# A change to a kernel

A Trainium2 kernel in Tile. Each change is traced through the code before it is run; then its result is given, and at the end why.

## The inputs

From the reference program:

~~~python
D_MODEL = 1024
BATCH = 1
SEQ = 1024
DEPTH = 1
D_MIX = D_MODEL
ATT_HEADS = 8
ATT_KV_HEADS = 2
ATT_HEAD_DIM = D_MIX // 16
ATT_WIDTH = ATT_HEADS * ATT_HEAD_DIM
ATT_KV_WIDTH = ATT_KV_HEADS * ATT_HEAD_DIM
WINDOW = 128
MLSTM_HEADS = 4
MLSTM_WIDTH = D_MIX - ATT_WIDTH
MLSTM_HEAD_DIM = MLSTM_WIDTH // MLSTM_HEADS
MLSTM_CHUNK = 64
QK_CONV_WIDTH = 4
IN_COLS = ATT_WIDTH + 2 * ATT_KV_WIDTH + 4 * MLSTM_WIDTH + 2 * MLSTM_HEADS
X_HEADS = 4
X_HEAD_DIM = D_MODEL // X_HEADS
MEM_LEN = 256
D_FF = 2816
FFN_CONV_WIDTH = 3
RMS_EPS = 1e-6
NEG_BIG = -1e30
kernel_name = 'hybrid_swa_mlstm_convffn_block'
_drawn_inputs = setup_inputs
def setup_inputs(seed: int = 0) -> dict:
    key = jax.random.key(seed)
    ks = jax.random.split(key, 22)
    f32 = jnp.float32
    def nrm(k, shape, scale):
        return jax.random.normal(k, shape, f32) * scale
    def gain(k, shape):
        return 1.0 + 0.02 * jax.random.normal(k, shape, f32)
    L = DEPTH
    f_bias = jnp.linspace(3.0, 6.0, MLSTM_HEADS, dtype=f32)
    return {
        'x': nrm(ks[0], (BATCH, SEQ, D_MODEL), 1.0),
        'mem': nrm(ks[1], (BATCH, MEM_LEN, D_MODEL), 1.0),
        'norm_mix_g': gain(ks[2], (L, D_MODEL)),
        'w_in': nrm(ks[3], (L, D_MODEL, IN_COLS), D_MODEL ** -0.5),
        'b_gate_if': jnp.concatenate(
            [nrm(ks[4], (L, MLSTM_HEADS), 0.1),
             f_bias[None] + nrm(ks[5], (L, MLSTM_HEADS), 0.1)], axis=-1),
        'conv_qk_w': nrm(ks[6], (L, QK_CONV_WIDTH, 2 * MLSTM_WIDTH), QK_CONV_WIDTH ** -0.5),
        'conv_qk_b': nrm(ks[7], (L, 2 * MLSTM_WIDTH), 0.02),
        'attn_sinks': nrm(ks[8], (L, ATT_HEADS), 0.5),
        'w_out': nrm(ks[9], (L, D_MIX, D_MODEL), D_MIX ** -0.5),
        'norm_xattn_g': gain(ks[10], (L, D_MODEL)),
        'norm_mem_g': gain(ks[11], (L, D_MODEL)),
        'wq_x': nrm(ks[12], (L, D_MODEL, X_HEADS * X_HEAD_DIM), D_MODEL ** -0.5),
        'wkv_x': nrm(ks[13], (L, D_MODEL, 2 * X_HEADS * X_HEAD_DIM), D_MODEL ** -0.5),
        'wo_x': nrm(ks[14], (L, X_HEADS * X_HEAD_DIM, D_MODEL), D_MODEL ** -0.5),
        'norm_ffn_g': gain(ks[15], (L, D_MODEL)),
        'w_up': nrm(ks[16], (L, D_MODEL, 2 * D_FF), D_MODEL ** -0.5),
        'conv_ffn_w': nrm(ks[17], (L, FFN_CONV_WIDTH, D_FF), FFN_CONV_WIDTH ** -0.5),
        'conv_ffn_b': nrm(ks[18], (L, D_FF), 0.02),
        'w_down': nrm(ks[19], (L, D_FF, D_MODEL), D_FF ** -0.5),
        'norm_final_g': gain(ks[20], (D_MODEL,)),
    }
def setup_inputs(seed=0):
    import zlib
    import numpy as np
    out = dict(_drawn_inputs(seed))
    spreads = {}
    factors = {'norm_mix_g': 7.131,
     'conv_qk_b': 42.356,
     'attn_sinks': 39.88,
     'norm_xattn_g': 8.0,
     'norm_mem_g': 8.0,
     'norm_ffn_g': 10.735,
     'conv_ffn_b': 30.078,
     'norm_final_g': 25.684}
    for name, (base, spread) in spreads.items():
        noise = np.random.default_rng([zlib.crc32(name.encode()), seed]).standard_normal(out[name].shape)
        drawn = base * np.exp(spread * noise) if base else spread * noise
        out[name] = jnp.asarray(drawn.astype(out[name].dtype))
    for name, factor in factors.items():
        out[name] = (out[name] * factor).astype(out[name].dtype)
    return out
~~~

## The kernel

This version passes the check below. Parts that the changes do not touch are left out, as marked.

~~~python
from contextlib import ExitStack
import concourse.bass as bass
import concourse.tile as tile
from concourse import mybir
from concourse.masks import make_identity
from concourse._compat import with_exitstack
F32 = mybir.dt.float32
F32R = mybir.dt.float32r
AF = mybir.ActivationFunctionType
ALU = mybir.AluOpType
AX = mybir.AxisListType
PSUM = bass.MemoryType.PSUM
DRAM = bass.MemoryType.DRAM
P = 128
S = 1024
D = 1024
KT = D // P
NB = S // P
HALF = 512
NM = 256
FF = 2816
NFF = FF // P
EPS = 1e-6
AH = 8
HD = 64
MH = 4
MD = 128
XH = 4
SLOT = 1024
WSLOT = 1024
NK = NFF // 2
PIECE = {"A11": 0, "S3": 1, "A12": 2, "A22": 3, "S1": 4, "S2": 5, "S4": 6}
class Pinned:
    on = False
    def __init__(self, tc, eng):
        self.tc, self.eng, self.last = tc, eng, None
    def __getattr__(self, name):
        f = getattr(self.eng, name)
        def call(*a, **k):
            ins = f(*a, **k)
            if Pinned.on:
                self.tc.keep_in_program_order(ins)
                self.last = ins.ins
            return ins
        return call
# ... lines 46 to 51 left out
):
    nc = tc.nc
    V, A, G, T = [Pinned(tc, e) for e in (nc.vector, nc.scalar, nc.gpsimd, nc.tensor)]
    const = ctx.enter_context(tc.tile_pool(name="const", bufs=1))
    wpool = ctx.enter_context(tc.tile_pool(name="wpool", bufs=3))
    big = ctx.enter_context(tc.tile_pool(name="big", bufs=33, reuse_waits="tile"))
    scr = ctx.enter_context(tc.tile_pool(name="scr", bufs=1, space=DRAM))
    mm = ctx.enter_context(tc.tile_pool(name="mm", bufs=3, space=PSUM))
    sm = ctx.enter_context(tc.tile_pool(name="sm", bufs=5, space=PSUM))
    def slot(name, dt=F32, pool=None):
        return (pool or big).tile([P, SLOT], dt, tag="t", name=name)
    def full(name, dt=F32, pool=None):
        return slot(name, dt, pool)[:, :S]
    def ps_mm(name):
        return mm.tile([P, HALF], F32, tag="mm", name=name)
    def ps_sm(name):
        return sm.tile([P, HALF], F32, tag="sm", name=name)
    ident = const.tile([P, P], F32, name="ident")
    make_identity(nc, ident)
    ones = const.tile([P, P], F32, name="ones")
    V.memset(ones, 1.0)
    mhalf = const.tile([P, NB], F32, name="mhalf")
    V.memset(mhalf, -0.5)
    warm = const.tile([P, 1], F32, name="warm")
    A.activation(warm, ones[:, 0:1], AF.Square)
    vec = const.tile([P, 160], F32, name="vec")
    A.dma_start(vec, vectors)
    def col(i):
        return vec[:, i:i + 1]
    G_MIX, G_X, G_MEM, G_FFN, C_QK, B_QK, C_FF, B_FF = 0, 8, 16, 24, 32, 64, 72, 138
    bgate = const.tile([P, 8], F32, name="bgate")
    sink = const.tile([P, 8], F32, name="sink")
    nsink = const.tile([P, 8], F32, name="nsink")
    def small_vectors():
        nc.sync.dma_start(bgate, b_gate_if.partition_broadcast(P).rearrange("q o n -> q (o n)"))
        nc.sync.dma_start(sink, attn_sinks.partition_broadcast(P).rearrange("q o n -> q (o n)"))
    wi = [0]
    def load_w(views, width):
        wi[0] += 1
        raw = wpool.tile([P, WSLOT], F32, tag="raw", name=f"raw{wi[0]}")
        hi = wpool.tile([P, WSLOT], F32R, tag="ws", name=f"whi{wi[0]}", bufs=6)
        lo = wpool.tile([P, WSLOT], F32R, tag="ws", name=f"wlo{wi[0]}", bufs=6)
        for fn, src in views:
# ... lines 95 to 102 left out
    def w_cols(w, c0, n, k0=0, kn=KT):
        src = w[k0 * P:(k0 + kn) * P, c0:c0 + n].rearrange("(k p) c -> p k c", p=P)
        hi, lo = load_w([(lambda t: t.rearrange("p (k c) -> p k c", k=kn), src)], kn * n)
        return [t[:, :kn * n].rearrange("p (k c) -> p k c", k=kn) for t in (hi, lo)]
    def three(ps, whi, wlo, ahi, alo, first, last, wstat=True):
        if wstat:
            T.matmul(ps, lhsT=whi, rhs=ahi, start=first, stop=False)
            T.matmul(ps, lhsT=whi, rhs=alo, start=False, stop=False)
            return T.matmul(ps, lhsT=wlo, rhs=ahi, start=False, stop=last)
        else:
            T.matmul(ps, lhsT=ahi, rhs=whi, start=first, stop=False)
            T.matmul(ps, lhsT=ahi, rhs=wlo, start=False, stop=False)
            return T.matmul(ps, lhsT=alo, rhs=whi, start=False, stop=last)
# ... lines 116 to 130 left out
    def split_psum(ps, hi, lo, scale=None):
        if scale is None:
            A.copy(hi, ps)
            V.tensor_tensor(lo, ps, hi.bitcast(F32), op=ALU.subtract)
        else:
            A.activation(hi, ps, AF.Copy, scale=scale)
            V.scalar_tensor_tensor(lo, ps, scale, hi.bitcast(F32), op0=ALU.mult, op1=ALU.subtract)
    def split_full(src, name):
        hi, lo = full(name + "h", F32R), full(name + "l", F32R)
        A.copy(hi, src)
        V.tensor_tensor(lo, src, hi.bitcast(F32), op=ALU.subtract)
        return hi, lo
    def rstd_of(dst, src):
        G.tensor_scalar(dst, src, 1.0 / D, EPS, op0=ALU.mult, op1=ALU.add)
        n = dst.shape[1]
        G.tensor_tensor(dst, dst, mhalf[:, 0:1].broadcast_to([P, n]) if n > NB else mhalf[:, :n], op=ALU.pow)
    xT_d = xT.rearrange("(k p) t -> k p t", p=P)
    x1_d = scr.tile([KT, P, S], F32, name="x1_d")
    x2_d = scr.tile([S, D], F32, name="x2_d")
    pc_d = scr.tile([NFF // 2, 7, P, HALF], F32, name="pc_d")
    gate_d = scr.tile([8, S], F32, name="gate_d")
    r1 = const.tile([P, NB], F32, name="r1")
    hT = [(full(f"hh{k}", F32R), full(f"hl{k}", F32R)) for k in range(KT)]
    ssq = const.tile([P, NB], F32, name="ssq")
    xin = [[full(f"xin{hf}_{s}").rearrange("p (q t) -> p q t", q=2) for s in range(4)] for hf in range(2)]
    vraw = [full(f"vraw{s}")[:, :784].rearrange("p (k c) -> p k c", k=2) for s in range(4)]
    def load_x(hf, s):
        nc.sync.dma_start(xin[hf][s], xT_d[2 * s:2 * s + 2, :, hf * HALF:(hf + 1) * HALF].rearrange("k p t -> p k t"))
    Pinned.on = True
# ... lines 160 to 170 left out
    for _ in range(8):
# ... lines 172 to 174 left out
    def gained(hf, k):
        sl = slice(hf * HALF, (hf + 1) * HALF)
        split_psum(xin[hf][k // 2][:, k % 2, :], hT[k][0][:, sl], hT[k][1][:, sl], col(G_MIX + k))
    def squares(hf, s):
        src = xin[hf][s].rearrange("p q t -> p (q t)")
        if s == 0:
            A.activation(sqs[hf], src, AF.Square)
        else:
            t = wpool.tile([P, WSLOT], F32, tag="raw", name=f"sq1_{hf}_{s}")
            A.activation(t, src, AF.Square)
            V.tensor_tensor(sqs[hf], sqs[hf], t, op=ALU.add)
    def root_mean(hf):
        hs = slice(hf * 4, hf * 4 + 4)
        pr = ps_sm(f"pr1_{hf}")
        for i in range(4):
            for q in range(2):
                T.matmul(pr[:, i:i + 1], lhsT=sqs[hf][:, q * HALF + i * P:q * HALF + (i + 1) * P], rhs=ones[:, 0:1],
                         start=q == 0, stop=q == 1)
        V.tensor_copy(ssq[:, hs], pr[:, 0:4])
        rstd_of(r1[:, hs], ssq[:, hs])
    def root_rows(hf):
        dg = full(f"dg1_{hf}")[:, 0:HALF]
        pr = ps_sm(f"prbc{hf}")
        for i in range(4):
            sl = slice(i * P, (i + 1) * P)
            V.tensor_scalar(dg[:, sl], ident, r1[:, hf * 4 + i:hf * 4 + i + 1], None, op0=ALU.mult)
            T.matmul(pr[:, sl], lhsT=ones, rhs=dg[:, sl], start=True, stop=True)
        V.tensor_copy(rbc[:, hf * HALF:(hf + 1) * HALF], pr)
    vparts = []
    def first_weights(s):
        hi, lo = [full(f"v{q}{s}", F32R)[:, :784].rearrange("p (k c) -> p k c", k=2) for q in ("hi", "lo")]
        A.copy(hi, vraw[s])
        V.tensor_tensor(lo, vraw[s], hi.bitcast(F32), op=ALU.subtract)
        vparts.append((hi, lo))
    vs = full("vs").rearrange("p (i c) -> p i c", c=P)
    gat = const.tile([P, NB, 36], F32, name="gat")
# ... lines 211 to 213 left out
    va_last = const.tile([P, MH, 129], F32, name="va_last")
    G.memset(va_last[:, :, 128:129], 1.0)
    def value_tile(h):
        t = slot(f"va{h}")[:, :(NB - 1) * 129].rearrange("p (c d) -> p c d", c=NB - 1)
        G.memset(t[:, :, 128:129], 1.0)
        va[h] = [t[:, c, :] for c in range(NB - 1)] + [va_last[:, h, :]]
# ... lines 220 to 222 left out
    def first_values(hf, s):
        for k in (2 * s, 2 * s + 1):
            if k == KT - 1:
                root_mean(hf)
            whi, wlo = vparts[s]
            for i in range(4):
                if k == 0:
                    pvg[hf][i] = (ps_mm if hf == 0 and i < 3 else ps_sm)(f"pvg{hf}_{i}")
                sl = slice((hf * 4 + i) * P, (hf * 4 + i + 1) * P)
                three(pvg[hf][i][:, 0:392], whi[:, k % 2, :], wlo[:, k % 2, :], hT[k][0][:, sl], hT[k][1][:, sl],
                      k == 0, k == KT - 1, wstat=False)
    def keep_values(hf):
        for j, ps in enumerate(pvg[hf]):
            i = hf * 4 + j
            for h in (0, 1):
                A.activation(va[h][i][:, 0:128], ps[:, h * P:(h + 1) * P], AF.Copy, scale=r1[:, i:i + 1])
            V.tensor_scalar(vs[:, i, :], ps[:, 256:384], r1[:, i:i + 1], None, op0=ALU.mult)
            for q in range(2):
                V.scalar_tensor_tensor(gat[:, i, 32 * q:32 * q + 4], ps[:, 384 + 4 * q:388 + 4 * q], r1[:, i:i + 1],
                                       bgate[:, 4 * q:4 * q + 4], op0=ALU.mult, op1=ALU.add)
# ... lines 243 to 259 left out
    Pinned.on = False
# ... lines 261 to 264 left out
    with ExitStack() as actx:
        ap = actx.enter_context(tc.tile_pool(name="ap", bufs=1, reuse_waits="tile"))
        fg = gat[:, :, 32:36]
        e = const.tile([P, NB, 4], F32, name="e")
        V.scalar_tensor_tensor(e, fg, -1.0, fg, op0=ALU.mult, op1=ALU.max)
        A.activation(e, e, AF.Exp, scale=-1.0)
        z = const.tile([P, NB, 4], F32, name="z")
        V.tensor_scalar(z, e, 2.0, None, op0=ALU.add)
        V.reciprocal(z, z)
        V.tensor_tensor(z, z, e, op=ALU.mult)
        z2 = const.tile([P, NB, 4], F32, name="z2")
        V.tensor_tensor(z2, z, z, op=ALU.mult)
        pl = const.tile([P, NB, 4], F32, name="pl")
# ... lines 278 to 280 left out
        V.scalar_tensor_tensor(pl, pl, 1.0, z, op0=ALU.add, op1=ALU.mult)
        V.tensor_scalar(fg, fg, 0.0, None, op0=ALU.min)
        V.scalar_tensor_tensor(fg, pl, -2.0, fg, op0=ALU.mult, op1=ALU.add)
        tok = const.tile([P, NB, 36], F32, name="tok")
        def gate_rows():
# ... lines 286 to 305 left out
            mprev = const.tile([4, NB], F32, name="mprev")
# ... lines 307 to 315 left out
        def gate_columns(both):
            pg = ps_sm("pgt")
            for i in range(NB):
                T.transpose(pg[:, i * 36:(i + 1) * 36], both[:, i * P:(i + 1) * P], ident[0:36, 0:36])
            V.tensor_copy(tok.rearrange("p c h -> p (c h)"), pg[:, 0:NB * 36])
        bias8 = ap.tile([P, AH, 2 * P], F32, name="bias8")
# ... lines 322 to 331 left out
        for h in range(MH):
# ... lines 333 to 379 left out
            W = abc.rearrange("p (c t) -> p c t", t=P)
# ... lines 381 to 388 left out
            C = None
            for hf in range(2):
# ... lines 391 to 395 left out
                sc = ap.tile([P, HALF], F32, tag="w2", name=f"sc{h}_{hf}", bufs=8)
# ... lines 397 to 402 left out
                kt = ap.tile([P, HALF], F32, tag="w2", name=f"kt{h}_{hf}", bufs=8)
# ... lines 404 to 408 left out
                for ci in range(4):
# ... lines 410 to 416 left out
                    if c < NB - 1:
                        pu = pn[:, 256:385]
                        T.matmul(pu, lhsT=kt[:, cs], rhs=va[h][c], start=True, stop=True)
                        Cn = ap.tile([P, 129], F32, tag="C", name=f"C{h}_{c}", bufs=3)
# ... lines 421 to 425 left out
                        C = Cn
                    dn = ap.tile([P, 1], F32, tag="dn", name=f"dn{h}_{c}", bufs=4)
# ... lines 428 to 431 left out
                    ho = ap.tile([P, P], F32, tag="ho", name=f"ho{h}_{c}", bufs=3)
# ... lines 433 to 447 left out
        held, pos = None, [None]
        for j in range(4):
# ... lines 450 to 473 left out
            def scores(n0, j=j, qT=qT, skj=skj, nskj=nskj):
                lows = [0 if n else P for n in (n0, n0 + 1)]
                tag = f"{j}_{n0}"
                st = ap.tile([P, 24], F32, tag="st", name=f"st{tag}", bufs=4)
# ... lines 478 to 480 left out
                for g in range(2):
                    gs = slice(g * HD, (g + 1) * HD)
                    pss = ps_sm(f"ps{tag}_{g}").rearrange("p (b c) -> p b c", b=2)
                    sg_ = ap.tile([P, HALF], F32, tag="w2", name=f"sS{tag}_{g}", bufs=8)
# ... lines 485 to 506 left out
            def values(n0, got, j=j):
# ... lines 508 to 513 left out
                for g in range(2):
                    pt = ps_sm(f"pt{tag}_{g}").rearrange("p (b k c) -> p b k c", b=2, k=2)
                    pT = ap.tile([P, HALF], F32, tag="w2", name=f"pT{tag}_{g}", bufs=8)
# ... lines 517 to 551 left out
    ep = ectx.enter_context(tc.tile_pool(name="ep", bufs=6, reuse_waits="tile"))
# ... lines 553 to 555 left out
    for i in range(2):
# ... lines 557 to 559 left out
        rm = const.tile([P, 1], F32, name=f"rm{i}")
        A.activation(sq, t, AF.Square, accum_out=rm)
        rstd_of(rm, rm)
        A.activation(t, t, AF.Copy, scale=rm)
# ... lines 564 to 570 left out
    def split_gain(src, name, gain):
        hi, lo = full(name + "h", F32R), full(name + "l", F32R)
        for h0 in range(0, S, HALF):
            sl = slice(h0, h0 + HALF)
            split_psum(src[:, sl], hi[:, sl], lo[:, sl], gain)
        return hi, lo
    def residual_in(dram, ct, name, pool=None):
        t = full(name, pool=pool)
        nc.sync.dma_start(t, dram[ct])
        return t
    def square_sum(acc, src, first, spare=None):
        if first:
            A.activation(acc, src, AF.Square)
        else:
            t = full("sqt") if spare is None else spare
            w = src.shape[1]
            A.activation(t[:, :w], src, AF.Square)
            V.tensor_tensor(acc, acc, t[:, :w], op=ALU.add)
    def rstd_cols(acc, name):
        pr = ps_sm(f"pr_{name}")
        for i in range(NB):
            T.matmul(pr[:, i:i + 1], lhsT=acc[:, i * P:(i + 1) * P], rhs=ones[:, 0:1], start=True, stop=True)
        r = const.tile([P, NB], F32, name=f"r_{name}")
        V.tensor_copy(r, pr[:, 0:NB])
        rstd_of(r, r)
        return r
# ... lines 597 to 602 left out
    for ct in range(KT):
        c0 = ct * P
        views = []
        for j in range(4):
            for s_, r0 in ((0, HD * j), (HD, 256 + HD * j)):
                views.append((lambda t, j=j, s_=s_: t[s_:s_ + HD, j * P:(j + 1) * P], wout[r0:r0 + HD, c0:c0 + P]))
        views.append((lambda t: t.rearrange("p (k c) -> p k c", k=KT)[:, 4:8, :],
                      wout[512:1024, c0:c0 + P].rearrange("(k p) c -> p k c", p=P)))
        w = load_w(views, S)
# ... lines 612 to 617 left out
        A.dma_start(x1_d[ct], x1)
        late.append((ct, x1))
        if ct < 5 or ct == KT - 1:
            hx += [split_gain(t, f"hx{c}", col(G_X + c)) for c, t in late]
# ... lines 622 to 624 left out
        for ps, _, nn in dense_T(w_cols(wkv, ct * P, P), hmk, f"pkx{ct}", n=NM):
# ... lines 626 to 639 left out
    rxs = const.tile([P, NB], F32, name="rxs")
    V.tensor_scalar(rxs, rx, 1.0 / 16.0, None, op0=ALU.mult)
    nrxs = const.tile([P, NB], F32, name="nrxs")
    V.tensor_scalar(nrxs, rx, -1.0 / 16.0, None, op0=ALU.mult)
    oT = []
    held, at = None, [None]
    with tc.tile_pool(name="xp", bufs=3, reuse_waits="tile") as xp:
        for h in range(XH):
            qx = []
            for s_ in range(2):
                ct = 2 * h + s_
                hi, lo = full(f"qxh{ct}", F32R), full(f"qxl{ct}", F32R)
                for ps, h0, nn in dense_T(w_cols(wq_x[0], ct * P, P), hx, f"pqx{ct}"):
                    split_psum(ps, hi[:, h0:h0 + nn], lo[:, h0:h0 + nn])
                qx.append((hi, lo))
            if h < XH - 1:
                o2 = [full(f"ox{h}_{d}", pool=ep) for d in range(2)]
            else:
                for c in range(4):
                    oT[c] = split_full(oT[c], f"o{c}")
                o2 = [(full(f"o{2 * h + d}h", F32R), full(f"o{2 * h + d}l", F32R)) for d in range(2)]
            def scores(i0, h=h, qx=qx):
                tag = f"x{h}_{i0}"
                pss = ps_sm(f"ps{tag}").rearrange("p (i m) -> p i m", i=2)
                st = xp.tile([P, 8], F32, tag="st", name=f"st{tag}", bufs=4)
                mx, nm, sums, rd = [st[:, 2 * q:2 * q + 2] for q in range(4)]
                sS = xp.tile([P, 2, NM], F32, tag="sS", name=f"sS{tag}", bufs=3)
                for ii in range(2):
# ... lines 668 to 674 left out
                for ii in range(2):
                    A.activation(sS[:, ii, :], pss[:, ii, :], AF.Exp, bias=nm[:, ii:ii + 1],
                                 scale=rxs[:, i0 + ii:i0 + ii + 1], accum_out=sums[:, ii:ii + 1])
                V.reciprocal(rd, sums)
                for ii in range(2):
                    V.tensor_scalar(sS[:, ii, :], sS[:, ii, :], rd[:, ii:ii + 1], None, op0=ALU.mult)
                return tag, sS
            def values(i0, got, h=h, o2=o2):
# ... lines 683 to 693 left out
                if i0 % 4 == 2:
                    for d in range(2):
# ... lines 696 to 700 left out
                        if h < XH - 1:
                            A.copy(o2[d][:, sl], po)
                        else:
                            split_psum(po, o2[d][0][:, sl], o2[d][1][:, sl])
                    if hf and h == XH - 2:
                        for d in range(2):
                            oT[2 * h + d] = split_full(oT[2 * h + d], f"o{2 * h + d}")
            for i0 in range(0, NB, 2):
                got = scores(i0)
                if held is not None:
                    held()
                held = lambda i0=i0, got=got, f=values: f(i0, got)
            oT += o2
        held()
    os_ = oT
    ectx.close()
    cp = ctx.enter_context(tc.tile_pool(name="cp", bufs=8, reuse_waits="tile"))
    wup, wdn = w_up[0], w_down[0]
    def pair(name, pool=None):
        return full(name, pool=pool).rearrange("p (q t) -> p q t", q=2)
    def split_block(src, name):
        t = full(name, F32R)
        hi, lo = t[:, 0:HALF], t[:, HALF:S]
        A.copy(hi, src)
        V.tensor_tensor(lo, src, hi.bitcast(F32), op=ALU.subtract)
        return hi, lo
    hidden = []
    acts = {n: [None] * 4 for n in ("B11", "B21", "B22", "T1", "T2", "T3", "T4")}
    banks = [0]
    class Up:
        def __init__(self, f):
            self.f = f
            self.w, self.out = {}, {}
            if self.second is wpool:
                self.c1 = wpool.tile([P, WSLOT], F32, tag="raw", name=f"c1_{f}")
            else:
                self.c1 = full(f"c1_{f}", pool=self.second)
            self.load(self.c1, f * P)
        def load(self, t, c0):
            nc.sync.dma_start(t.rearrange("p (k c) -> p k c", k=KT),
                              wup[:, c0:c0 + P].rearrange("(k p) c -> p k c", p=P))
        def split(self, w, act):
            t = wpool.tile([P, WSLOT], F32R, tag="ws", name=f"w{self.f}_{act}", bufs=6)
            hi, lo = t[:, 0:HALF], t[:, HALF:S]
            A.copy(hi, w)
            V.tensor_tensor(lo, w, hi.bitcast(F32), op=ALU.subtract)
            self.w[act] = hi, lo
        def product(self, act):
            banks[0] += 1
            ps = (ps_mm if banks[0] % 8 < 3 else ps_sm)(f"pu{self.f}_{act}")
            hi, lo = self.w[act]
            for k in range(4):
                ks = slice(k * P, (k + 1) * P)
                three(ps, hi[:, ks], lo[:, ks], acts[act][k][0], acts[act][k][1], k == 0, k == 3)
            return ps
        def load_second(self):
            if self.second is wpool:
                self.c2 = wpool.tile([P, WSLOT], F32, tag="raw", name=f"c2_{self.f}")
            else:
                self.c2 = full(f"c2_{self.f}", pool=self.second)
            self.load(self.c2, FF + self.f * P)
        def sums(self, s12, s4):
            a11, a12 = self.c1[:, 0:HALF], self.c1[:, HALF:S]
            a21, a22 = self.c2[:, 0:HALF], self.c2[:, HALF:S]
            s1, s2, s3 = s12[:, 0, :], s12[:, 1, :], a21
            V.tensor_tensor(s1, a21, a22, op=ALU.add)
            V.tensor_tensor(s2, s1, a11, op=ALU.subtract)
            V.tensor_tensor(s4, a12, s2, op=ALU.subtract)
            V.tensor_tensor(s3, a11, a21, op=ALU.subtract)
            self.s = {"B22": s4, "T3": s3, "B11": a11, "B21": a12, "T1": s1, "T2": s2, "T4": a22}
        def ready(self, act):
            if act not in self.w:
                self.split(self.s[act], act)
        def multiply(self, act):
            self.ready(act)
            self.out[act] = self.product(act)
        def combine(self, act):
            ps = self.out[act]
            if act == "B22":
                self.u = full(f"fu{self.f}", pool=big if self.f < 3 else cp)
                A.copy(self.u[:, 0:HALF], ps)
            if act == "T3":
                self.c = pair(f"c{self.f}", big)
                A.copy(self.c[:, 1, :], ps)
            u12, u11, c22, c21 = self.u[:, 0:HALF], self.u[:, HALF:S], None, None
            if act != "B22":
                c22, c21 = [self.c[:, q, :] for q in range(2)]
            if act == "B11":
                A.copy(c22, ps)
            if act == "B21":
                V.tensor_tensor(u11, ps, c22, op=ALU.add)
            if act == "T2":
                V.tensor_tensor(c22, ps, c22, op=ALU.add)
                V.tensor_tensor(c21, c21, c22, op=ALU.add)
                V.tensor_tensor(u12, u12, c22, op=ALU.add)
                V.tensor_tensor(u12, self.out["T1"], u12, op=ALU.add)
                V.tensor_tensor(c22, self.out["T1"], c21, op=ALU.add)
            if act == "T4":
                V.tensor_tensor(c21, ps, c21, op=ALU.add)
                if 2 < self.f < NFF - 1:
                    self.end()
        def end(self):
            f, u = self.f, self.u
            acc = full(f"fa{f}", pool=cp)
            A.activation(acc, u, AF.Identity, scale=col(C_FF + 2 * NFF + f), bias=col(B_FF + f))
            for d in (1, 2):
                V.scalar_tensor_tensor(acc[:, d:], u[:, :S - d], col(C_FF + (2 - d) * NFF + f), acc[:, d:],
                                       op0=ALU.mult, op1=ALU.add)
            A.activation(acc, acc, AF.Silu)
            V.tensor_tensor(acc, acc, self.c.rearrange("p q t -> p (q t)"), op=ALU.mult)
            hidden.append(acc)
            if f % 2:
                self.hidden_sums(f // 2, *hidden[f - 1:f + 1])
        def hidden_sums(self, kp, a, b):
            queue = nc.sync if kp < NK - 1 else G
            a1, a2, b1, b2 = a[:, 0:HALF], a[:, HALF:S], b[:, 0:HALF], b[:, HALF:S]
            t = full(f"hs{kp}", pool=cp)
            s1, s2 = t[:, 0:HALF], t[:, HALF:S]
            def keep(q, n, src):
                queue.dma_start(pc_d[kp, q:q + n].rearrange("q p c -> p q c"), src.rearrange("p (q c) -> p q c", q=n))
            keep(PIECE["A12"], 2, b)
            V.tensor_tensor(s1, a2, b2, op=ALU.add)
            V.tensor_tensor(s2, s1, a1, op=ALU.subtract)
            keep(PIECE["S1"], 2, t)
            V.tensor_tensor(a2, a1, a2, op=ALU.subtract)
            keep(PIECE["A11"], 2, a)
            V.tensor_tensor(b1, b1, s2, op=ALU.subtract)
            keep(PIECE["S4"], 1, b1)
    ups = []
    s4s = {}
    def s4_tile(f):
        if f in (2, 3) or f % 2 == 0:
            s4s[f // 2] = pair(f"s4_{f}", cp if f == 3 else None)
        return s4s[f // 2][:, f % 2, :]
    xps = [[], []]
    rbs = []
    natural = None
    def normed(hf, k, q):
        t = xps[hf][k][:, q, :]
        V.scalar_tensor_tensor(t, t, col(G_FFN + k + 4 * q), rbs[hf], op0=ALU.mult, op1=ALU.mult)
        return t
    def rms_sums(hf, sqf):
        pr = ps_sm(f"prf{hf}")
        for i in range(4):
            T.matmul(pr[:, i:i + 1], lhsT=sqf[:, i * P:(i + 1) * P], rhs=ones[:, 0:1], start=True, stop=True)
        rf = const.tile([P, 4], F32, name=f"rf{hf}")
        V.tensor_copy(rf, pr[:, 0:4])
        rstd_of(rf, rf)
        return rf
    def rms_rows(hf, rf):
        dg = full(f"dgf{hf}")
        prb = ps_sm(f"prfb{hf}")
        for i in range(4):
            sl = slice(i * P, (i + 1) * P)
            A.activation(dg[:, sl], ident, AF.Copy, scale=rf[:, i:i + 1])
            T.matmul(prb[:, sl], lhsT=ones, rhs=dg[:, sl], start=True, stop=True)
        rbs.append(dg[:, HALF:S])
        A.copy(rbs[hf], prb)
    for hf in range(2):
        sl = slice(hf * HALF, (hf + 1) * HALF)
        sqf = pair(f"sqf{hf}")
        for k in range(4):
            xq = pair(f"x2_{hf}_{k}", cp)
            xps[hf].append(xq)
            nc.sync.dma_start(xq, x1_d.rearrange("(q k) p t -> k p q t", q=2)[k][:, :, sl])
            st = full(f"x2s{hf}_{k}").rearrange("p (q c) -> p q c", q=2)
            for q in range(2):
                ct = k + 4 * q
                whi, wlo = w_cols(wo_x[0], ct * P, P)
                last = hf == 1 and ct == KT - 1
                if last:
                    Pinned.on = True
                    for act in ("B22", "T3"):
                        ups[0].ready(act)
                ps = ps_mm(f"pyx{hf}_{ct}")
                for kk in range(KT):
                    mmi = three(ps, whi[:, kk, :], wlo[:, kk, :], os_[kk][0][:, sl], os_[kk][1][:, sl],
                                kk == 0, kk == KT - 1)
                    if kk == 1 and natural is not None:
                        with tc.issue_after(mmi.ins):
                            natural()
                if hf == 1 and ct == 0:
                    with tc.issue_after(mmi.ins):
                        rms_rows(0, rf)
                    for k_ in range(4):
                        b22 = normed(0, k_, 1)
                        acts["B22"][k_] = split_block(b22, f"B22_{k_}")
                        if k_ == 0:
                            t3 = pair("t3")
                        V.tensor_tensor(t3[:, k_ % 2, :], b22, normed(0, k_, 0), op=ALU.subtract)
                        acts["T3"][k_] = split_block(t3[:, k_ % 2, :], f"T3_{k_}")
                V.tensor_tensor(xq[:, q, :], ps, xq[:, q, :], op=ALU.add)
                square_sum(sqf[:, 0, :], xq[:, q, :], ct == 0, sqf[:, 1, :])
                if last:
                    ups[0].multiply("B22")
                    ups[1].sums(pair("s1"), s4_tile(1))
                def natural(hf=hf, k=k, q=q, ct=ct, sl=sl, src=xq[:, q, :], dst=st[:, q, :]):
                    pt = ps_sm(f"ptn{hf}_{k}_{q}")
                    for i in range(4):
                        T.transpose(pt[:, i * P:(i + 1) * P], src[:, i * P:(i + 1) * P], ident)
                    A.copy(dst, pt)
                    nc.sync.dma_start(x2_d[sl, ct * P:(ct + 1) * P].rearrange("(i p) c -> p i c", p=P),
                                      dst.rearrange("p (i c) -> p i c", c=P))
                if last:
                    natural()
            if hf and k == 1:
                Up.second = big
                for f in range(2):
                    ups.append(Up(f))
                    ups[f].load_second()
                ups[0].sums(pair("s0"), s4_tile(0))
                Up.second = wpool
        rf = rms_sums(hf, sqf[:, 0, :])
    u0, u1 = ups
    u0.combine("B22")
    u2 = Up(2)
    u2.load_second()
    ups.append(u2)
    u0.multiply("T3")
    u1.ready("B22")
    u1.multiply("B22")
    u2.sums(pair("s2"), s4_tile(2))
    rms_rows(1, rf)
    u0.combine("T3")
    u1.combine("B22")
    u1.ready("T3")
    u1.multiply("T3")
    u2.ready("B22")
    u1.combine("T3")
    u2.multiply("B22")
    u2.ready("T3")
    u2.combine("B22")
    u2.multiply("T3")
    b12, b22, b11, b21 = [[xps[hf][k][:, q, :] for k in range(4)] for hf in range(2) for q in range(2)]
    def block(name, make, between=(), pools=(None,) * 4):
        lows = []
        for k in range(5):
            if k < 4:
                src = make(k)
                t = full(f"{name}_{k}", F32R, pool=pools[k])
                hi, lo = t[:, 0:HALF], t[:, HALF:S]
                A.copy(hi, src)
                acts[name][k] = hi, lo
                lows.append((lo, src, hi))
            if k:
                lo, src, hi = lows[k - 1]
                V.tensor_tensor(lo, src, hi.bitcast(F32), op=ALU.subtract)
            if k < len(between):
                between[k]()
    def less(dst, a, b):
        def make(k):
            V.tensor_tensor(dst[k], a[k], b[k], op=ALU.subtract)
            return dst[k]
        return make
    three_ups = (u0, u1, u2)
    def ready(act):
        return [lambda u=u: u.ready(act) for u in three_ups]
    def all_of(act):
        for u in three_ups:
            u.multiply(act)
        for u in three_ups:
            u.combine(act)
    nothing = lambda: None
    block("B11", lambda k: normed(1, k, 0), [nothing, nothing] + ready("B11")[:2] + [lambda: u2.combine("T3")])
    all_of("B11")
    block("B21", lambda k: normed(1, k, 1), [nothing] + ready("B21"))
    all_of("B21")
    block("T1", less(b12, b12, b11), [nothing] + ready("T1"))
    all_of("T1")
    block("T2", less(b22, b22, b12), ready("T2"))
    for u in three_ups:
        u.multiply("T2")
    for u in three_ups:
        u.ready("T4")
    block("T4", less(b21, b21, b22), pools=(None, None, cp, cp))
    def ahead(f):
        u = Up(f)
        u.load_second()
        u.sums(pair(f"s{f}", cp if f == 3 else None), s4_tile(f))
        ups.append(u)
    for u in three_ups:
        u.combine("T2")
    for u in three_ups:
        u.multiply("T4")
    ahead(3)
    for act in ("B22", "T3"):
        ups[3].ready(act)
    for u in three_ups:
        u.combine("T4")
    Pinned.on = False
    for f in range(3, NFF):
        for act in ("B22", "T3"):
            ups[f].multiply(act)
            ups[f].combine(act)
        if f == 3:
            for u in three_ups:
                u.end()
        if f < NFF - 1:
            ahead(f + 1)
        for act in ("B11", "B21", "T1", "T2", "T4"):
            ups[f].multiply(act)
            ups[f].combine(act)
    xr_ = []
    for i in range(NB):
        xr_.append(full(f"x2n{i}"))
        nc.sync.dma_start(xr_[i], x2_d[i * P:(i + 1) * P, :])
    gfb = full("gfb")
    nc.sync.dma_start(gfb, norm_final_g.partition_broadcast(P))
    cols = [slice(0, HALF), slice(HALF, S)]
    U = [pair(f"U{i}") for i in range(2)]
    U = [U[i // 2][:, i % 2, :] for i in range(4)]
    kept = {}
    def rows(kp, odd, h):
        k = 2 * kp + odd
        return wdn[k * P:(k + 1) * P, cols[h]]
    def step(name, piece, kp):
        raw = full(f"dr{name}_{kp}")
        b = raw[:, HALF:S]
# ... lines 1019 to 1021 left out
        if name in ("P5", "P7"):
            other = wpool.tile([P, WSLOT], F32, tag="raw", name=f"do{name}_{kp}")[:, 0:HALF]
            nc.sync.dma_start(other, rows(kp, 0, 1 if name == "P7" else 0))
            V.tensor_tensor(b, b, other, op=ALU.subtract)
        if name == "P6":
            V.tensor_tensor(b, b, kept[kp], op=ALU.subtract)
        if name == "P4":
            V.tensor_tensor(b, kept[kp], b, op=ALU.subtract)
        if name in ("P5", "P6"):
            kept[kp] = b
        ring = not (name == "P4" and kp < NK - 3 or name == "P1" and kp < 3)
        hi, lo = [wpool.tile([P, WSLOT], F32R, tag="ws", name=f"d{q}{name}_{kp}", bufs=6) if ring
                  else full(f"d{q}{name}_{kp}", F32R) for q in "hl"]
        A.copy(hi, raw)
        V.tensor_tensor(lo, raw, hi.bitcast(F32), op=ALU.subtract)
        return hi, lo
    def bank(name):
        banks[0] += 1
        return (ps_mm if banks[0] % 8 < 3 else ps_sm)(name)
    def along(ps, i, parts, kp):
        hi, lo = parts
        sl = slice(i * P, (i + 1) * P)
        three(ps, hi[:, HALF:S], lo[:, HALF:S], hi[:, sl], lo[:, sl], kp == 0, kp == NK - 1, wstat=False)
    todo = []
    def work(n):
        while todo and n:
            todo.pop(0)()
            n -= 1
    def multiply_all(name, piece):
        ps = [bank(f"pd{name}_{i}") for i in range(4)]
        n = -(-len(todo) // (NK - 2))
        for kp in range(NK):
            parts = step(name, piece, kp)
            if name == "P1" and kp == 2:
                ups[-1].end()
            for i in range(4):
                along(ps[i], i, parts, kp)
# ... lines 1059 to 1062 left out
    def later(f, *a):
        todo.append(lambda: f(*a))
    def add(i, h, src, op=ALU.add):
        x = xr_[i][:, cols[h]]
        V.tensor_tensor(x, x, src, op=op)
    ots, mss = {}, {}
    def half_done(i, h, early):
        if i not in ots:
            ots[i] = full(f"ot{i}", pool=cp), full(f"sq{i}", pool=cp)
            mss[i] = const.tile([P, 2], F32, name=f"ms{i}", tag="ms", bufs=8)
        ot, sq = ots[i]
        A.activation(sq[:, cols[h]], xr_[i][:, cols[h]], AF.Square, scale=D ** -0.5, accum_out=mss[i][:, h:h + 1])
        if early:
            G.tensor_scalar(mss[i][:, h:h + 1], mss[i][:, h:h + 1], EPS, None, op0=ALU.add)
            G.tensor_tensor(ot[:, cols[h]], xr_[i][:, cols[h]], gfb[:, cols[h]], op=ALU.mult)
    def root(i):
        ms = mss[i]
        G.tensor_tensor(ms[:, 0:1], ms[:, 1:2], ms[:, 0:1], op=ALU.add)
        G.tensor_tensor(ms[:, 0:1], ms[:, 0:1], mhalf[:, 0:1], op=ALU.pow)
    def finish(i, early):
        ot, r3 = ots[i][0], mss[i][:, 0:1]
        late = 1 - early
        V.scalar_tensor_tensor(ot[:, cols[late]], xr_[i][:, cols[late]], r3, gfb[:, cols[late]],
                               op0=ALU.mult, op1=ALU.mult)
        A.activation(ot[:, cols[early]], ot[:, cols[early]], AF.Copy, scale=r3)
        for h in (late, early):
            (A if h == early and i == NB - 1 else nc.sync).dma_start(
                out[0][i * P:(i + 1) * P, cols[h]], ot[:, cols[h]])
    for i, p1 in enumerate(multiply_all("P1", "A11")):
        later(A.copy, U[i], p1)
        later(add, i, 0, p1)
    for i, p2 in enumerate(multiply_all("P2", "A12")):
        later(add, i, 0, p2)
    for i, p5 in enumerate(multiply_all("P5", "S1")):
        later(add, i, 1, p5)
        later(add, 4 + i, 1, p5)
    for i, p6 in enumerate(multiply_all("P6", "S2")):
        later(lambda i, p: V.tensor_tensor(U[i], U[i], p, op=ALU.add), i, p6)
        later(add, i, 1, U[i])
    for i in range(4):
        later(add, 4 + i, 1, U[i])
        later(add, 4 + i, 0, U[i])
    for i, p3 in enumerate(multiply_all("P3", "S4")):
        later(add, i, 1, p3)
        later(half_done, i, 0, True)
        later(half_done, i, 1, False)
        later(root, i)
        later(finish, i, 0)
    for i, p7 in enumerate(multiply_all("P7", "S3")):
        later(add, 4 + i, 1, p7)
        later(add, 4 + i, 0, p7)
# ... lines 1114 to 1116 left out
    for kp in range(NK):
        parts.append(step("P4", "A22", kp))
        for i in range(2):
            along(ps[i], i, parts[kp], kp)
        work(2)
    work(-1)
    Pinned.on = True
    for i in range(4):
        if i > 1:
            for kp in range(NK):
                along(ps[i], i, parts[kp], kp)
        add(4 + i, 0, ps[i], ALU.subtract)
        half_done(4 + i, 0, False)
        root(4 + i)
        finish(4 + i, 1)
    Pinned.on = False
_OUTS = [((1, 1024, 1024), 'float32')]
def kernel(**inputs):
# ... lines 1135 to 1155 left out
    for name, v in ins.items():
        v = _np.ascontiguousarray(v)
        arrays[f"in_{name}_dram"] = v
        args.append(nc.dram_tensor(f"in_{name}_dram", v.shape, _mybir.dt.from_np(v.dtype), kind="ExternalInput").ap())
    for i, (shape, dtype) in enumerate(_OUTS):
        dt = _mybir.dt.from_np(_np.dtype(dtype))
        args.append(nc.dram_tensor(f"out_{i}_dram", shape, dt, kind="ExternalOutput").ap())
# ... lines 1163 to 1168 left out
~~~

## The check

Each version is built for the chip and then run in the instruction-level simulator with its race detector on. The run must end, and the outputs must be finite and agree with the reference within bounds. A version can fail by a data race, a semaphore race, a deadlock, NaN or inf, wrong values, a read of memory that it has not written, or a refusal by the build. The simulator fills memory that was never written with NaN and refuses most reads of bytes that still belong to an earlier tile. Tile gives a tile its slot at its first write; tiles of one tag take their slots in the order in which the code first writes them, while other ready work may be reordered; a deadlock over slots is found when the kernel is built. The race detector takes semaphore waits and drains, with what follows from them, as order. Queue order serves between TensorE's matmuls and transposes, except in the row-tile case below; on another engine it does not order a compute instruction's write after an earlier compute instruction's read, whatever the distance. It also counts as data races, when nothing orders them, two engines on one PSUM bank and 32-partition quadrant, reads included; two matmuls from different row tiles of one tiling mode into one bank and quadrant; and two Pool instructions in which different Q7 cores both read or both write the same 16 partitions, the cores being counted from each operand's start partition. A wait on an engine's compute instruction covers its earlier compute instructions. Most reads of SBUF or PSUM bytes last written under another tensor's name are refused, padding included.

## Change 1, to the kernel above

~~~diff
--- before.py
+++ after.py
@@ -739,12 +739,14 @@
         def load(self, t, c0):
             nc.sync.dma_start(t.rearrange("p (k c) -> p k c", k=KT),
                               wup[:, c0:c0 + P].rearrange("(k p) c -> p k c", p=P))
-        def split(self, w, act):
+        def split_high(self, w, act):
             t = wpool.tile([P, WSLOT], F32R, tag="ws", name=f"w{self.f}_{act}", bufs=6)
             hi, lo = t[:, 0:HALF], t[:, HALF:S]
             A.copy(hi, w)
-            V.tensor_tensor(lo, w, hi.bitcast(F32), op=ALU.subtract)
             self.w[act] = hi, lo
+            return lambda: V.tensor_tensor(lo, w, hi.bitcast(F32), op=ALU.subtract)
+        def split(self, w, act):
+            self.split_high(w, act)()
         def product(self, act):
             banks[0] += 1
             ps = (ps_mm if banks[0] % 8 < 3 else ps_sm)(f"pu{self.f}_{act}")
@@ -780,7 +782,7 @@
                 self.u = full(f"fu{self.f}", pool=big if self.f < 3 else cp)
                 A.copy(self.u[:, 0:HALF], ps)
             if act == "T3":
-                self.c = pair(f"c{self.f}", big)
+                self.c = pair(f"c{self.f}", big if self.f < NFF - 1 else cp)
                 A.copy(self.c[:, 1, :], ps)
             u12, u11, c22, c21 = self.u[:, 0:HALF], self.u[:, HALF:S], None, None
             if act != "B22":
@@ -912,94 +914,95 @@
                 Up.second = wpool
         rf = rms_sums(hf, sqf[:, 0, :])
     u0, u1 = ups
-    u0.combine("B22")
     u2 = Up(2)
     u2.load_second()
     ups.append(u2)
-    u0.multiply("T3")
-    u1.ready("B22")
-    u1.multiply("B22")
-    u2.sums(pair("s2"), s4_tile(2))
-    rms_rows(1, rf)
-    u0.combine("T3")
-    u1.combine("B22")
-    u1.ready("T3")
-    u1.multiply("T3")
-    u2.ready("B22")
-    u1.combine("T3")
-    u2.multiply("B22")
-    u2.ready("T3")
-    u2.combine("B22")
-    u2.multiply("T3")
     b12, b22, b11, b21 = [[xps[hf][k][:, q, :] for k in range(4)] for hf in range(2) for q in range(2)]
-    def block(name, make, between=(), pools=(None,) * 4):
-        lows = []
-        for k in range(5):
-            if k < 4:
-                src = make(k)
-                t = full(f"{name}_{k}", F32R, pool=pools[k])
-                hi, lo = t[:, 0:HALF], t[:, HALF:S]
-                A.copy(hi, src)
-                acts[name][k] = hi, lo
-                lows.append((lo, src, hi))
-            if k:
-                lo, src, hi = lows[k - 1]
-                V.tensor_tensor(lo, src, hi.bitcast(F32), op=ALU.subtract)
-            if k < len(between):
-                between[k]()
+    queue = []
+    def later_on(f, *a):
+        queue.append(lambda: f(*a))
+    def step_on(lag=2):
+        while len(queue) > lag:
+            queue.pop(0)()
+    def weights(u, act):
+        later_on(u.split_high(u.s[act], act))
+        later_on(u.multiply, act)
+        step_on(3)
     def less(dst, a, b):
         def make(k):
             V.tensor_tensor(dst[k], a[k], b[k], op=ALU.subtract)
             return dst[k]
         return make
+    def block(name, make, pools=(None,) * 4):
+        for k in range(4):
+            src = make(k)
+            t = full(f"{name}_{k}", F32R, pool=pools[k])
+            hi, lo = t[:, 0:HALF], t[:, HALF:S]
+            A.copy(hi, src)
+            acts[name][k] = hi, lo
+            later_on(lambda lo=lo, src=src, hi=hi: V.tensor_tensor(lo, src, hi.bitcast(F32), op=ALU.subtract))
+            step_on()
     three_ups = (u0, u1, u2)
-    def ready(act):
-        return [lambda u=u: u.ready(act) for u in three_ups]
-    def all_of(act):
+    def combine(act):
         for u in three_ups:
-            u.multiply(act)
-        for u in three_ups:
-            u.combine(act)
-    nothing = lambda: None
-    block("B11", lambda k: normed(1, k, 0), [nothing, nothing] + ready("B11")[:2] + [lambda: u2.combine("T3")])
-    all_of("B11")
-    block("B21", lambda k: normed(1, k, 1), [nothing] + ready("B21"))
-    all_of("B21")
-    block("T1", less(b12, b12, b11), [nothing] + ready("T1"))
-    all_of("T1")
-    block("T2", less(b22, b22, b12), ready("T2"))
+            later_on(u.combine, act)
+    u0.multiply("T3")
+    weights(u1, "B22")
+    weights(u1, "T3")
+    u2.sums(pair("s2"), s4_tile(2))
+    u0.combine("B22")
+    rms_rows(1, rf)
+    weights(u2, "B22")
+    later_on(u0.combine, "T3")
+    weights(u2, "T3")
+    later_on(u1.combine, "B22")
+    block("B11", lambda k: normed(1, k, 0))
+    later_on(u1.combine, "T3")
+    weights(u0, "B11")
+    later_on(u2.combine, "B22")
+    for u in (u1, u2):
+        weights(u, "B11")
+    later_on(u2.combine, "T3")
+    block("B21", lambda k: normed(1, k, 1))
     for u in three_ups:
-        u.multiply("T2")
+        weights(u, "B21")
+    combine("B11")
+    block("T1", less(b12, b12, b11))
     for u in three_ups:
-        u.ready("T4")
+        weights(u, "T1")
+    combine("B21")
+    block("T2", less(b22, b22, b12))
+    for u in three_ups:
+        weights(u, "T2")
     block("T4", less(b21, b21, b22), pools=(None, None, cp, cp))
+    for u in three_ups:
+        weights(u, "T4")
+    later_on(u0.combine, "T2")
     def ahead(f):
         u = Up(f)
         u.load_second()
         u.sums(pair(f"s{f}", cp if f == 3 else None), s4_tile(f))
         ups.append(u)
-    for u in three_ups:
-        u.combine("T2")
-    for u in three_ups:
-        u.multiply("T4")
+    step_on(0)
     ahead(3)
     for act in ("B22", "T3"):
         ups[3].ready(act)
-    for u in three_ups:
-        u.combine("T4")
+    for act in ("T2", "T4"):
+        for u in three_ups:
+            if (u.f, act) != (0, "T2"):
+                u.combine(act)
     Pinned.on = False
     for f in range(3, NFF):
         for act in ("B22", "T3"):
             ups[f].multiply(act)
             ups[f].combine(act)
-        if f == 3:
-            for u in three_ups:
-                u.end()
         if f < NFF - 1:
             ahead(f + 1)
-        for act in ("B11", "B21", "T1", "T2", "T4"):
+        for n, act in enumerate(("B11", "B21", "T1", "T2", "T4")):
             ups[f].multiply(act)
             ups[f].combine(act)
+            if f == 3 and n in (0, 2, 3):
+                three_ups[n - n // 2].end()
     xr_ = []
     for i in range(NB):
         xr_.append(full(f"x2n{i}"))
~~~

### Trace

**1. The diff, in order.**
- `split` becomes `split_high` plus a returned lambda that writes `lo`. Tag "ws", 6 slots.
- `combine("T3")` puts `c21` in `cp` (8 slots), other `c{f}` stay in `big` (tag "t", 33 slots).
- The three-column phase becomes a FIFO `queue`. `step_on(lag)` drains it, `weights` makes the high copy at once and defers the low part and the product, and `block` defers the low parts. Banks come from `mm` (3) and `sm` (5).
- The T4 products precede the T2 combines. Only `u0.combine("T2")` is queued, and the others follow `ahead(3)`.
- `end()` of u0, u1 and u2 moves to f == 3, after B11, T1 and T2.

**2. Queue by hand, first trips.** `later_on(u.split_high(...))` evaluates its argument, so the tile and `A.copy` are issued at once.
- `u0.multiply("T3")` is bank count 2 (mm).
- u1 B22 leaves [lo, m]. u1 T3 makes length 4, so lo(u1 B22) is popped.
- u2 B22 pops m(u1 B22), count 3 (sm), and lo(u1 T3).
- u2 T3 pops m(u1 T3) 4, lo(u2 B22) and m(u2 B22) 5.
- B11 k=0 pops u0.combine T3, lo(u2 T3) and m(u2 T3) 6. k=1 pops u1.combine B22.

Is a low half read before it is written? The FIFO puts each lo before its product, and block lows enter before the weights whose products use them. That closes.

**3. Remaining queue trips.**
- u1's B11 weights pop u1.combine T3 and m(u0 B11) 7. u2's weights pop u2.combine B22.
- B21 k=0 pops m(u1 B11) 8 and m(u2 B11) 9, both mm. k=1 pops u2.combine T3.
- B21 products are 10, 11, 12. T1 products are 13, 14, 15 (all sm). m(u2 T1) and two B21 combines are popped at T2 k=0.
- T2 products are 16, 17, 18 (mm), and T4 products are 19, 20, 21 (sm).

So all six `fu0..2` and `c0..2` have been first written before block T1 begins.

**4. PSUM.** Could `sm` overflow? At count 15 the live banks are 11, 12, 13, 14 and 15, five of five, which fits. At 21 the holders are 13, 14, 15, 19 and 20, and the release comes from u0.combine T2, traced after m(u2 T4). That combine runs on VectorE and needs only u0's T1 and T2 products. In-order queues per engine therefore still make progress: TensorE waits for VectorE, and VectorE does not wait for product 21. No cycle is shown there if the pin is per engine.

**5. Tag "ws".** At most a few splits run ahead of their products. By u0's B11 split, m(u2 T3) has been issued. Six slots hold.

**6. Values.** Does an in-place `less` overwrite something with a pending reader? T1 writes b12, T2 writes b22 and T4 writes b21. B21's last low part, which reads b21, is popped in the B21 weights. T2's lows read b22 and precede T4, which only reads b22. The combine order B22, T3, B11, B21, T2, T4 per column is kept, and T1's bank is read in T2's combine. The numbers are unchanged.

**7. Slots of `big` in the pinned part.** `full(..., pool=None)` takes `big`. Each `block` tile holds hi and lo, one slot per k. Who is alive as block T2 starts?
- acts B22, T3, B11, B21, T1: 5 × 4 = 20. All are needed by f ≥ 3.
- `fu0`, `fu1`, `fu2`, `c0`, `c1`, `c2`: 6. The first is `pool=big if self.f < 3`, the second `big if self.f < NFF - 1`. They live until `end()`.
- `c2_0`, `c2_1`: 2. They were allocated with `Up.second = big`. Their a22 half is `"T4": a22`, not yet split.
- `s0`, `s1`, `s2` pairs: 3. `"T2": s2` is in the second half, not yet split.

The sum is 31. `c1_0` and `c1_1` are free after the B21 splits, `s4_*` after B22, and `dgf1` after `normed(1, k, 1)`. Block T1 peaked at the same 31 with T1_3, so it fits.

**8. Block T2.** T2_0 is the 32nd slot and T2_1 the 33rd. T2_2 would be the 34th, against `bufs=33`. Which instruction frees a slot?
- `s0` is freed by the high copy and low subtract of `weights(u0, "T2")`. Both are issued after the whole block: `for u in three_ups: weights(u, "T2")`.
- `c2_0` needs the T4 weights, which are later still.
- `fu`/`c` need `end()`, after f == 3's products.
- The acts need the loop over f.

Nothing before T2_2's copy, nor any item then in the queue (lows of T2, combine B21), releases a `big` tile.

**9. Can the release jump ahead?** `A` and `V` are `Pinned` objects, and `Pinned.on` is True from the last `ct` until after the combines. Each call does `self.tc.keep_in_program_order(ins)`. T2_2's first write is `A.copy(hi, src)`. The copy that reads `s0` for T2 is a later `A.copy` on the same engine, so it cannot pass. T2_2 waits for a slot whose reader stands behind it on ScalarE, which is a cycle.

**10. Cross-check against the earlier form.** There, block T2 had `ready("T2")` as its `between`. T2_0 was the 32nd, then s0's splits freed one slot before T2_1, s1's before T2_2 and s2's before T2_3, so the count stayed at 32. `u.ready("T4")` preceded block T4, freeing `c2_0` and `c2_1`: 24 + 6 + 2 = 32. The removed interleaving was thus what kept 33 enough. Block T4 repeats the fault: 24 + 6 + 2 + 2 = 34 at T4_1.

**11. Remaining places.**
- `cp`: T4_2 and T4_3 need xps[0][0] and xps[0][1], whose last readers precede them.
- At f == 3, `c3` makes 33 in `big`, and `ahead(4)` needs two more. The loop is unpinned and u0.end() uses `cp`, so it can run first and free two.
- `c21` in `cp` joins T4_2, T4_3, fu21 and fa20, so it fits.

**12. Weighing.** The values and queue order hold, and the banks hold with a per-engine pin. The certain fault is met at T2_2: 34 live tiles for 33 slots, with the freeing copy pinned behind the waiting one. The forecast is a slot deadlock found when the kernel is built. The remaining doubt is how strictly `keep_in_program_order` binds.

Verdict before the run: it deadlocks (chance of passing: 6 in 100).

### Result

The version deadlocked.

~~~text
DeadlockException: Deadlock detected!
Tile c1_4_7297 (needed by I-7298, InstDMACopy from kernel.py::740) is waiting for a slot of tag 'raw' of pool 'wpool' (bufs=3); all of that tag's slots are held by c1_3_7238, c2_2_6799, c2_3_7240.
Tile T2_2_7112 (needed by I-7113, InstTensorCopy from kernel.py::40) is waiting for a slot of tag 't' of pool 'big' (bufs=33); all of that tag's slots are held by B11_0_6884, B11_1_6903, B11_2_6908, B11_3_6912, B21_0_6943, B21_1_6973, B21_2_6978, B21_3_6982, B22_0_6409, B22_1_6419, B22_2_6428, B22_3_6437, T1_0_7009, T1_1_7041, T1_2_7045, T1_3_7049, T2_0_7076, T2_1_7108, T3_0_6415, T3_1_6424, T3_2_6433, T3_3_6442, c0_6886, c1_6921, c2_0_6575, c2_1_6579, c2_6975, fu0_6825, fu1_6905, fu2_6939, s0_6581, s1_6776, s2_6819.
If the tiles on a line above must be live at the same time, raise bufs= for their tag or give some of them another tag.
  line 1166, in kernel: with _tile.TileContext(nc) as tc:
~~~

## Trying a fix

Steps 8 to 10 found it: the 33 tiles listed for `big` are step 7's 31 plus T2_0 and T2_1, and T2_2 waits for splits pinned behind its copy. The c1_4 line only follows, as c2_2 awaits its T4 split. Both blocks need weight splits first.

~~~diff
--- before.py
+++ after.py
@@ -972,11 +972,19 @@
         weights(u, "T1")
     combine("B21")
+    def split_ahead(act):
+        for u in three_ups:
+            later_on(u.split_high(u.s[act], act))
+            step_on()
+    split_ahead("T2")
     block("T2", less(b22, b22, b12))
     for u in three_ups:
-        weights(u, "T2")
+        later_on(u.multiply, "T2")
+        step_on()
+    split_ahead("T4")
     block("T4", less(b21, b21, b22), pools=(None, None, cp, cp))
-    for u in three_ups:
-        weights(u, "T4")
+    for u in (u0, u1):
+        later_on(u.multiply, "T4")
     later_on(u0.combine, "T2")
+    later_on(u2.multiply, "T4")
     def ahead(f):
         u = Up(f)
~~~

Low halves popped before T2_2 release `s0`, `s1` and `s2`, so `big` reaches 32 at T2_3; with `c2_0` and `c2_1` released it is 32 again at T4_1. Tag "ws" needs six: three T1 plus three T2 tiles, then three T2 plus three T4. Queuing `u0.combine` before the last T4 product frees its fifth `sm` bank without a forward wait. The risk left is f == 3, where `ahead(4)` needs two slots from `u0.end()`, traced later but unpinned. Chance of passing: 80 in 100.

The patched version passed the check.

The run confirms that 33 slots of `big` suffice once the high copies of the T2 and T4 splits precede their blocks, with the last two low halves of each popped inside its block; the risk at f == 3 did not appear. Block T2 did not need all its splits first: before the change `ready("T2")` ran inside it. The forecast's six for tag "ws" was too high: when u0's T2 tile is first written, only u1's and u2's T1 products are still queued, and both are popped before u1's T2 split, so by the code's order three tiles are live at once there, and again at the T4 splits. It was not run on a chip. The patch cures the fault for the check. It gives up issuing these splits after their blocks, and u2's T4 product now follows `u0.combine`.

## Why change 1 failed

A tile takes its slot at its first write, so a live count above `bufs` is harmless only if the release can run before that write; the check's text gives the first part. `keep_in_program_order`, in the code, holds the releasing copy behind the waiting one. Before the change, `ready("T2")` ran between the block's tiles and `ready("T4")` before its block, so releases came first.

On a chip. The build stops while the instructions are being ordered, so no program exists and nothing reaches a chip.

The trace in hindsight. Steps 7 to 9 decided it. A detail of step 8 is off: at T2_2's copy the queue holds just the lows of T2_0 and T2_1, since the last B21 combine was popped at k=1; the conclusion stands. The doubt about how strictly `keep_in_program_order` binds is settled for this case: the copies did not pass. Step 10's second fault, T4_1 as the 34th tile, was not run, and the patched version lacks it. Step 4's order for product 21 is not the patched version's, which queues `u0.combine` for T2 before that product. The `cp` and f == 3 counts of step 11 concern lines that the patched version keeps, and it built and ran. The `raw` wait of `c1_4` was not forecast by the trace, but it is a consequence of the same block.

To carry over. When reads that free slots, such as weight splits, are moved after first writes of new tiles of the same tag, count the live tiles of the tag at each of those writes, and check whether the read that frees a slot is held, by a pin or by what it depends on, behind the write that needs it.
